# A change to a kernel

A Trainium2 kernel in Tile. Each change is traced through the code before it is run; then its result is given, and at the end why.

## The inputs

From the reference program:

~~~python
D_MODEL = 1024
BATCH = 1
SEQ = 2048
DEPTH = 1
GRID_W = 64
CTX_LEN = 256
D_MIX = D_MODEL
RET_DIM = 64
RET_WIDTH = D_MIX // 2
RET_HEADS = RET_WIDTH // RET_DIM
RWKV_DIM = 64
RWKV_WIDTH = D_MIX - RET_WIDTH
RWKV_HEADS = RWKV_WIDTH // RWKV_DIM
DECAY_LORA = 64
ICLR_LORA = 64
GATE_LORA = 128
CHUNK = 128
CONV_W = 3
N_EXPERTS = 16
EC_CAPACITY = 2
D_EXPERT = D_MODEL
ROPE_BASE = 10000.0
NORM_EPS = 1e-6
RWKV_GN_EPS = 64e-5
RET_COLS = 5 * RET_WIDTH
RWKV_SPLITS = (RWKV_WIDTH, RWKV_WIDTH, RWKV_WIDTH, DECAY_LORA, DECAY_LORA, ICLR_LORA, GATE_LORA, GATE_LORA)
RWKV_COLS = sum(RWKV_SPLITS)
D_IN = RET_COLS + RWKV_COLS
kernel_name = 'hybrid_retention_rwkv7_ecmoe_dit_layer'
_drawn_inputs = setup_inputs
def setup_inputs(seed: int = 0) -> dict:
    key = jax.random.key(seed)
    ks = jax.random.split(key, 24)
    nrm = lambda k, shape, s: s * jax.random.normal(k, shape, jnp.float32)
    L, D, W, E, F = DEPTH, D_MODEL, RWKV_WIDTH, N_EXPERTS, D_EXPERT
    return {
        'x': nrm(ks[0], (BATCH, SEQ, D), 1.0),
        'c': nrm(ks[1], (BATCH, D), 1.0),
        'ctx': nrm(ks[2], (BATCH, CTX_LEN, D), 1.0),
        'c_ctx': nrm(ks[3], (D,), 1.0),
        'w_mod': nrm(ks[4], (L, D, 6 * D), 0.5 * D ** -0.5),
        'b_mod': nrm(ks[5], (L, 6 * D), 0.02),
        'norm_gains': 1.0 + nrm(ks[6], (L, 4, D), 0.1),
        'w_in': nrm(ks[7], (L, D, D_IN), D ** -0.5),
        'rwkv_conv': jnp.array([0.3, 1.0, 0.3], jnp.float32)[None, :, None] + nrm(ks[8], (L, CONV_W, RWKV_COLS), 0.05),
        'rwkv_w0': jnp.linspace(-6.0, -1.0, W, dtype=jnp.float32) + nrm(ks[9], (L, 2, W), 0.1),
        'rwkv_w2': nrm(ks[10], (L, 2, DECAY_LORA, W), 0.5 * DECAY_LORA ** -0.5),
        'rwkv_a0': nrm(ks[11], (L, W), 0.1),
        'rwkv_a2': nrm(ks[12], (L, ICLR_LORA, W), 0.5 * ICLR_LORA ** -0.5),
        'rwkv_g2': nrm(ks[13], (L, 2, GATE_LORA, W), GATE_LORA ** -0.5),
        'rwkv_k_k': 0.85 + nrm(ks[14], (L, W), 0.05),
        'rwkv_k_a': 1.0 + nrm(ks[15], (L, W), 0.05),
        'rwkv_r_k': nrm(ks[16], (L, W), 0.1),
        'rwkv_lnx_w': 1.0 + nrm(ks[17], (L, W), 0.1),
        'rwkv_lnx_b': nrm(ks[18], (L, W), 0.02),
        'w_out': nrm(ks[19], (L, D_MIX, D), D_MIX ** -0.5),
        'w_router': nrm(ks[20], (L, D, E), D ** -0.5),
        'w_gate': nrm(ks[21], (L, E, D, F), D ** -0.5),
        'w_up': nrm(ks[22], (L, E, D, F), D ** -0.5),
        'w_down': nrm(ks[23], (L, E, F, D), F ** -0.5),
    }
def setup_inputs(seed=0):
    import zlib
    import numpy as np
    out = dict(_drawn_inputs(seed))
    spreads = {}
    factors = {'rwkv_lnx_b': 6.423}
    for name, (base, spread) in spreads.items():
        noise = np.random.default_rng([zlib.crc32(name.encode()), seed]).standard_normal(out[name].shape)
        drawn = base * np.exp(spread * noise) if base else spread * noise
        out[name] = __import__('jax').numpy.asarray(drawn.astype(out[name].dtype))
    for name, factor in factors.items():
        out[name] = (out[name] * factor).astype(out[name].dtype)
    return out
~~~

## The kernel

This version passes the check below. Parts that the changes do not touch are left out, as marked.

~~~python
from contextlib import ExitStack
import numpy as np
import concourse.bass as bass
import concourse.tile as tile
from concourse import mybir
from concourse._compat import with_exitstack
F32 = mybir.dt.float32
F32R = mybir.dt.float32r
BF16 = mybir.dt.bfloat16
I32 = mybir.dt.int32
AF = mybir.ActivationFunctionType
OP = mybir.AluOpType
AX = mybir.AxisListType
PSUM = bass.MemoryType.PSUM
D = 1024
T = 2048
TC = 256
HD = 64
W = 512
KT = 8
RET = 2560
# ... lines 22 to 24 left out
DECAY_RATE = float(np.exp(np.float32(-0.5)))
# ... lines 26 to 68 left out
def body(ctx: ExitStack, tc, a, out, scratch, stop=None, only=None):
    nc = tc.nc
    g = K()
    consts = ctx.enter_context(tc.tile_pool(name="consts", bufs=1))
    ident = consts.tile([128, 128], F32, name="ident")
# ... lines 74 to 78 left out
    w_in = a["w_in"].rearrange("l d n -> (l d) n")
# ... lines 80 to 87 left out
    def params():
        with tc.tile_pool(name="pp", bufs=2) as pool, tc.tile_pool(name="ppp", bufs=2, space=PSUM) as pps:
            raw = pool.tile([128, 128], F32, name="praw", bufs=1)
            nc.vector.memset(raw, 0.0)
            def rows(r0, src, n):
                nc.sync.dma_start(out=raw[r0:r0 + n, :], in_=src.rearrange("o (n c) -> (o n) c", c=128))
            conv = a["rwkv_conv"].rearrange("l t n -> (l t) n")
            for t in range(3):
                rows(P_CONV + 16 * t, conv[t:t + 1, 0:1664], 13)
                nc.sync.dma_start(out=raw[P_CONV + 16 * t + 13:P_CONV + 16 * t + 14, 0:64],
                                  in_=conv[t:t + 1, 1664:1728])
                rows(P_CONV + 16 * t + 14, conv[t:t + 1, 1728:1984], 2)
            w0 = a["rwkv_w0"].rearrange("l t n -> (l t) n")
            for t in range(2):
                rows(P_W0 + 4 * t, w0[t:t + 1, :], 4)
            for r0, name in ((P_A0, "rwkv_a0"), (P_KK, "rwkv_k_k"), (P_KA, "rwkv_k_a"), (P_RK, "rwkv_r_k")):
                rows(r0, a[name], 4)
            rows(P_G, gains[0:1, :], 8)
            rows(P_C, a["c"], 8)
            nc.sync.dma_start(out=raw[P_C + 8:P_C + 16, :], in_=a["c_ctx"].rearrange("(n c) -> n c", c=128))
            rows(P_B, b_mod[:, 0:2048], 16)
            pt = pps.tile([128, 128], F32, name="pt")
            nc.tensor.transpose(pt, raw, ident)
            nc.vector.tensor_copy(prm, pt[:, 0:P_N])
# ... lines 112 to 118 left out
            wv = w_mod.rearrange("(k p) n -> p k n", p=128)
            pm = pps.tile([128, 16, 2], F32, name="pm", bufs=1)
            for j in range(8):
                w = pool.tile([128, KT, 256], F32, name="wm", bufs=3)
                nc.sync.dma_start(out=w, in_=wv[:, :, 256 * j:256 * j + 256])
# ... lines 124 to 128 left out
            nc.vector.tensor_add(sh1, pm[:, 0:8, :], bb[:, 0:8, None].to_broadcast([128, 8, 2]))
            nc.vector.tensor_add(s1, pm[:, 8:16, :], bb[:, 8:16, None].to_broadcast([128, 8, 2]))
            nc.vector.tensor_scalar(s1, s1, 1.0, None, op0=OP.add)
            nc.vector.tensor_mul(s1, s1, prm[:, P_G:P_G + 8, None].to_broadcast([128, 8, 2]))
# ... lines 133 to 135 left out
    if not only:
        nc.vector.tensor_scalar(nk_k, prm[:, P_KK:P_KK + 4], -1.0, None, op0=OP.mult)
    ka1 = consts.tile([128, 4], F32, name="ka1")
    if not only:
        nc.vector.tensor_scalar(ka1, prm[:, P_KA:P_KA + 4], -1.0, 1.0, op0=OP.mult, op1=OP.add)
    eps1 = consts.tile([128, 1], F32, name="eps1")
    nc.vector.memset(eps1, EPS)
    NTOK = T + TC
    g.r, g.nkk, g.b, g.km = (scratch(n, [4, 128, NTOK]) for n in ("s_r", "s_nkk", "s_b", "s_km"))
    g.sf, g.sb = (scratch(n, [4, 128, NTOK]) for n in ("s_sf", "s_sb"))
# ... lines 146 to 151 stand in the diff
            nc.sync.dma_start(out=xt[r0:r0 + ap.shape[0], :], in_=ap)
        junk = pool.tile([128, D], F32, name="hjunk", bufs=1)
        ss = pool.tile([128, 1], F32, name="hss", bufs=6)
        nc.scalar.activation(junk[:n], xt[:n], AF.Square, accum_out=ss[:n])
        nc.scalar.activation(ss[:n], ss[:n], AF.Sqrt, scale=1.0 / D, bias=eps1[:n])
        nc.vector.reciprocal(ss[:n], ss[:n])
        nc.vector.tensor_scalar(xt[:n], xt[:n], ss[:n], None, op0=OP.mult)
        return xt
    def spread(pool, pps, tiles, n, s, hi, lo, c0):
        m = len(tiles) * n
        for k in range(KT):
            pt = pps.tile([128, 512], F32, name="ht", bufs=3)
            for i, xt in enumerate(tiles):
                nc.tensor.transpose(pt[:, i * n:(i + 1) * n], xt[:n, 128 * k:128 * k + 128], ident[:n, :n])
            h = pool.tile([128, 512], F32, name="hh", bufs=3)
            nc.scalar.activation(h[:, :m], pt[:, :m], AF.Identity, scale=s1[:, k, s:s + 1], bias=sh1[:, k, s:s + 1])
            nc.scalar.copy(out=hi[:, k, c0:c0 + m], in_=h[:, :m])
            nc.vector.tensor_sub(lo[:, k, c0:c0 + m], h[:, :m], hi[:, k, c0:c0 + m].bitcast(F32))
    def prep_halo():
        with tc.tile_pool(name="ph", bufs=1) as pool, tc.tile_pool(name="php", bufs=1, space=PSUM) as pps:
# ... lines 172 to 174 left out
        prep_halo()
    HALOS = {511: 0, 512: 1, 1535: 2, 1536: 3}
    def u_pass(segs):
        width = sum(n + 2 for _, _, n in segs)
        with ExitStack() as es:
            big = es.enter_context(tc.tile_pool(name="ub", bufs=1))
# ... lines 181 to 187 stand in the diff
                c0 = 0
                for s, t0, n in segs:
                    src = ctx_d if s else x_d
                    for tok, col in ((t0 - 1, c0), (t0 + n, c0 + 1 + n)):
                        for i, dst in enumerate((hi, lo)):
                            hv = zero if s or tok < 0 or tok >= T else halo[:, :, i, HALOS[tok]:HALOS[tok] + 1]
                            nc.vector.tensor_copy(dst[:, :, col:col + 1], hv.bitcast(F32))
                    for o in range(0, n, 512):
                        m = min(512, n - o)
                        xs = [normed(pool, src, 128, [(0, src[t0 + o + j:t0 + o + j + 128, :])])
                              for j in range(0, m, 128)]
# ... lines 199 to 208 stand in the diff
        wv = w_in.rearrange("(k p) n -> p k n", p=128)
        NP = len(pieces)
        ntok = sum(p[2] for p in pieces)
        offs = [sum(p[2] for p in pieces[:i]) for i in range(NP)]
        def weights(*cols):
            raw = wp.tile([128, KT, 256], F32, name="wraw")
            n = 0
            for c, m in cols:
                nc.sync.dma_start(out=raw[:, :, n:n + m], in_=wv[:, :, c:c + m])
                n += m
            h = wp.tile([128, KT, 256], F32R, name="whi")
            l = wp.tile([128, KT, 256], F32R, name="wlo")
            for k in range(0, KT, 4):
                nc.scalar.copy(out=h[:, k:k + 4, :n], in_=raw[:, k:k + 4, :n])
                nc.vector.tensor_sub(l[:, k:k + 4, :n], raw[:, k:k + 4, :n], h[:, k:k + 4, :n].bitcast(F32))
            return h, l
        def col_of(s, t0):
            return T + t0 if s else t0
        base_p = tp
        def conv(w, wc, m, pi, prow, dst):
            h, l = w
            s, t0, n, c0 = pieces[pi]
            for o in range(0, n, 256):
                ps = pps.tile([128, 258], F32, name="pu", bufs=3)
                cs_ = slice(c0 + o, c0 + o + 258)
                for k in range(KT):
                    for j, (x, y) in enumerate(((h, hi), (l, hi), (h, lo))):
# ... lines 236 to 239 left out
                t1 = base_p.tile([128, 256], F32, name="cv1", bufs=2)
                nc.scalar.activation(t1[:m], ps[:m, 1:257], AF.Copy, scale=w_[1])
                t2 = base_p.tile([128, 256], F32, name="cv2", bufs=2)
                nc.vector.scalar_tensor_tensor(t2[:m], ps[:m, 0:256], w_[0], t1[:m], op0=OP.mult, op1=OP.add)
                nc.vector.scalar_tensor_tensor(d, ps[:m, 2:258], w_[2], t2[:m], op0=OP.mult, op1=OP.add)
        iclr = tp.tile([128, 4, ntok], F32, name="iclr")
        sub = ExitStack()
        tp = sub.enter_context(tc.tile_pool(name="ul", bufs=1, reuse_waits="tile"))
        lw = tp.tile([128, 2, W], F32, name="lw")
# ... lines 249 to 251 left out
        g2 = tp.tile([128, 2, W], F32, name="g2")
        nc.sync.dma_start(out=g2, in_=a["rwkv_g2"].rearrange("l t r n -> r (l t) n"))
        wt = weights((RET + 1536, 128), (RET + 1664, 64))
        for pi, (s, t0, n, _) in enumerate(pieces):
            tw = tp.tile([128, 512], F32, name="tw", bufs=2)
# ... lines 257 to 260 left out
            for hp in range(4):
                cs_ = slice(128 * hp, 128 * hp + 128)
                for d, dst in enumerate((g.sf, g.sb)):
# ... lines 264 to 266 left out
                    sg = tp.tile([128, 512], F32, name="sg", bufs=3)
# ... lines 268 to 275 left out
        wt = weights((RET + 1728, 256))
        for pi, (s, t0, n, _) in enumerate(pieces):
            if s:
                continue
            for d in range(2):
                sg = tp.tile([128, 512], F32, name="sg", bufs=3)
                conv(wt, 128 * d, 128, pi, 14 + d, sg)
                nc.scalar.activation(sg[:, :n], sg[:, :n], AF.Sigmoid)
                for j in range(0, n, 128):
                    ps = pps.tile([128, 512], F32, name="pz", bufs=2)
                    nc.tensor.matmul(ps, sg[:, j:j + 128], g2[:, d, :], start=True, stop=True)
                    gt = tp.tile([128, 512], F32, name="gt", bufs=2)
                    nc.scalar.copy(out=gt, in_=ps)
                    nc.scalar.dma_start(out=g.g[d][t0 + j:t0 + j + 128, :], in_=gt)
        sub.close()
        sub = ExitStack()
        tp = sub.enter_context(tc.tile_pool(name="uk", bufs=1, reuse_waits="tile"))
# ... lines 293 to 295 left out
        for bi in range(0, 12, 2):
            wt = weights(*[(RET + base[nm] + 128 * hp, 128) for nm, hp in blocks[bi:bi + 2]])
            for j in range(2):
                nm, hp = blocks[bi + j]
                if nm == "k":
                    kms[hp] = tp.tile([128, ntok], F32, name="km", bufs=2)
                for pi, (s, t0, n, _) in enumerate(pieces):
                    if nm == "r" and s:
                        continue
                    c = col_of(s, t0)
                    cv = tp.tile([128, 512], F32, name="cv", bufs=2)
                    conv(wt, 128 * j, 128, pi, base[nm] // 128 + hp, cv)
                    km = kms[hp][:, offs[pi]:offs[pi] + n]
                    if nm == "k":
                        k_piece(cv[:, :n], iclr[:, hp, offs[pi]:offs[pi] + n], km, hp, c, n, tp, pps)
                    elif nm == "r":
                        nc.sync.dma_start(out=g.r[hp, :, c:c + n], in_=cv[:, :n])
                        rk = tp.tile([128, 512], F32, name="rk", bufs=2)
                        nc.vector.scalar_tensor_tensor(rk[:, :n], cv[:, :n], prm[:, P_RK + hp:P_RK + hp + 1], km,
                                                       op0=OP.mult, op1=OP.mult)
# ... lines 316 to 319 left out
                        nc.vector.tensor_copy(dots[:, t0 // 128:t0 // 128 + n // 128, 2 * hp:2 * hp + 2],
                                              ps[:, :n // 128, :])
                    else:
                        ps = pps.tile([128, 4, 128], F32, name="pz", bufs=2)
                        for i in range(n // 128):
                            nc.tensor.transpose(ps[:, i, :], cv[:, 128 * i:128 * i + 128], ident)
                        vt = tp.tile([128, 4, 128], F32, name="gt", bufs=2)
                        nc.scalar.copy(out=vt[:, :n // 128], in_=ps[:, :n // 128])
# ... lines 328 to 368 stand in the diff
        ps = pps.tile([128, 512], F32, name="pz", bufs=2)
        nc.tensor.matmul(ps[:, :n], blk, sq[:, :n], start=True, stop=True)
        rn = tp.tile([128, 512], F32, name="rn", bufs=2)
        nc.scalar.activation(rn[:, :n], ps[:, :n], AF.Sqrt)
        nc.vector.tensor_scalar(rn[:, :n], rn[:, :n], 1e-12, None, op0=OP.max)
        nc.vector.reciprocal(rn[:, :n], rn[:, :n])
        nk = tp.tile([128, 512], F32, name="nk", bufs=2)
        nc.vector.scalar_tensor_tensor(nk[:, :n], k, nk_k[:, hp:hp + 1], rn[:, :n], op0=OP.mult, op1=OP.mult)
        nc.sync.dma_start(out=g.nkk[hp, :, c:c + n], in_=nk[:, :n])
        b = tp.tile([128, 512], F32, name="b", bufs=2)
        nc.vector.scalar_tensor_tensor(b[:, :n], nk[:, :n], -1.0, ic, op0=OP.mult, op1=OP.mult)
        nc.sync.dma_start(out=g.b[hp, :, c:c + n], in_=b[:, :n])
        t = tp.tile([128, 512], F32, name="sq", bufs=2)
        nc.vector.tensor_scalar(t[:, :n], ic, prm[:, P_KA + hp:P_KA + hp + 1], ka1[:, hp:hp + 1],
                                op0=OP.mult, op1=OP.add)
        nc.gpsimd.tensor_mul(km, t[:, :n], k)
        nc.sync.dma_start(out=g.km[hp, :, c:c + n], in_=km)
# ... lines 386 to 390 left out
    C = 64
    NB = 256
    g.y = [scratch(n, [T, W]) for n in ("s_yf", "s_yb")]
    def rwkv():
        with ExitStack() as es:
            one = es.enter_context(tc.tile_pool(name="s1", bufs=1))
            two = es.enter_context(tc.tile_pool(name="s2", bufs=2))
            pps = es.enter_context(tc.tile_pool(name="sp", bufs=1, space=PSUM))
            sc = one.tile([128, 642], F32, name="scan")
            nc.sync.dma_start(out=sc, in_=a["c_scan"])
# ... lines 401 to 457 stand in the diff
                ab = one.tile([128, 2, 2, 8, C], F32, name="ab")
                st.rb = two.tile([128, 2, 2, 8, C], F32, name="rb")
                nz = 1 if is_ctx else 2
                for q in range(2):
                    for m in range(2):
                        for hh in range(2):
                            ps = pps.tile([128, 4, 128], F32, name="pA", bufs=2)
                            p = slice(64 * hh, 64 * hh + 64)
                            for s in range(4):
                                nc.tensor.matmul(ps[:, s, 0:64 * nz], bkv[p, s, m, q, :],
                                                 av[p, s, 2 * m + q, 0:nz, :], start=True, stop=True)
                            for z, dst in ((0, ab), (1, st.rb))[:nz]:
                                nc.vector.tensor_mul(dst[:, q, m, hh:8:2, :], ps[:, :, 64 * z:64 * z + 64],
                                                     mask[:, None, 64 * z:64 * z + 64].to_broadcast([128, 4, 64]))
                at = one.tile([128, 2, 4, 128], F32, name="at")
                for m in range(2):
                    ps = pps.tile([128, 4, 128], F32, name="pt", bufs=1)
# ... lines 475 to 487 stand in the diff
                        r0 = 64 * q + 32 * b2
                        src = ab[r0:r0 + 32, q].rearrange("p m h (y z t) -> p t y z (m h)", y=2, z=2)[:, :, b2]
                        src = rev(src)
                        nc.vector.transpose(out=xp[r0:r0 + 32].rearrange("p t j -> p (t j)"), in_=src)
                ma = one.tile([128, 16, 16], F32, name="ma")
                rj = (lambda x: x[:, :, ::-1]) if d else (lambda x: x)
                nc.vector.tensor_scalar(ma, rj(xp[:, :, 0:16]), half[:, 0:1], None, op0=OP.mult)
                nc.vector.scalar_tensor_tensor(ma, rj(xp[:, :, 16:32]), half[:, 1:2], ma, op0=OP.mult, op1=OP.add)
                dm = one.tile([128, 16, 16], F32, name="dm")
                nc.gpsimd.tensor_copy(dm, eye.rearrange("p (t j) -> p t j", j=16))
                for j in range(15):
                    tmp = one.tile([128, 256], F32, name="dtmp", bufs=2)
                    tv = tmp[:, 0:(15 - j) * (j + 1)].rearrange("p (t c) -> p t c", c=j + 1)
                    sh = [128, 15 - j, j + 1]
                    nc.gpsimd.tensor_mul(tv, ma[:, j + 1:16, j:j + 1].to_broadcast(sh),
                                         dm[:, j:j + 1, 0:j + 1].to_broadcast(sh))
                    nc.gpsimd.tensor_add(dm[:, j + 1:16, 0:j + 1], dm[:, j + 1:16, 0:j + 1], tv)
# ... lines 505 to 511 stand in the diff
                        for dst, view in ((Dt, "p z t j -> p t z j"), (Dn, "p z t j -> p j z t")):
                            o = dst[r0:r0 + 32].rearrange("p u (y z t) -> p t y z u", y=2, z=2)[:, :, b2]
                            i_ = dx[r0:r0 + 32].rearrange(view)
                            nc.vector.transpose(out=rev(o), in_=i_[:, :, :, ::-1] if d else i_)
                xn = one.tile([128, 16, C], F32, name="xn")
                for q in range(2):
                    p = slice(64 * q, 64 * q + 64)
                    nc.gpsimd.tensor_mul(xn[p], ab[p, q].rearrange("p m h t -> p (m h) t"),
                                         off[p, None, :].to_broadcast([64, 16, 64]))
                def units(fn, evac):
                    for m in range(2):
                        ps = pps.tile([128, 8, C], F32, name="pD", bufs=2)
# ... lines 524 to 527 left out
                H = [slice(0, 64), slice(64, 128)]
                qt = one.tile([128, 16, C], F32, name="qt")
                units(lambda ps, q, m, h: nc.tensor.matmul(ps[H[q], h, :], xn[H[q], 8 * m + h, :],
                                                           Dn[H[q], 8 * m + h, :], start=True, stop=True),
                      lambda ps, m: nc.scalar.copy(out=qt[:, 8 * m:8 * m + 8, :], in_=ps))
                y = Dt
                for it in range(3):
                    yn = one.tile([128, 16, C], F32, name="hy", bufs=2)
                    units(lambda ps, q, m, h: nc.tensor.matmul(ps[H[q], h, :], qt[H[q], 8 * m + h, :],
                                                               y[H[q], 8 * m + h, :], start=True, stop=True),
# ... lines 538 to 544 stand in the diff
                      lambda ps, m: nc.scalar.copy(out=f0[:, 8 * m:8 * m + 8, :], in_=ps))
                def put_u(ps, m):
                    for q in range(2):
# ... lines 548 to 554 stand in the diff
                        for s in range(4):
                            for hh in range(2):
                                nc.tensor.matmul(ps[H[hh], m, s, :], at[H[q], m, s, 64 * hh:64 * hh + 64],
                                                 y[H[q], 8 * m + 2 * s + hh, :], start=True, stop=True)
                    nc.scalar.copy(out=st.pt[:, q:4:2], in_=ps)
                return st
            pc = pps.tile([128, 3, 2, 4, C], F32, name="pC", bufs=1)
            def chain(st, store, last):
                d = st.d
                H = [slice(0, 64), slice(64, 128)]
                hc = lambda h: slice(64 * h, 64 * h + 64)
                by_hh = lambda x: x.rearrange("p (s h t) -> p h s t", h=2, t=C)
                pus, pys, pz = (pc[:, 0, 0], pc[:, 1, 0]), (pc[:, 1, 1], pc[:, 2, 0]), pc[:, 0, 1]
                o2 = (1, 0) if d else (0, 1)
                for m in o2:
                    for q in o2:
                        c = 2 * m + q
                        z = Z[d]
                        if z is not None:
                            for h in range(8):
                                s, hh = h // 2, h % 2
                                nc.tensor.matmul(pus[hh][H[q], s, :], st.pt[H[hh], c, s, :], z[H[hh], s, :],
                                                 start=True, stop=True)
                            for hh in range(2):
                                uv = by_hh(st.uv[H[q], q, m, :])[:, hh]
                                nc.vector.tensor_add(uv, pus[hh][H[q]], uv)
                        if not (last and c == (0 if d else 3)):
                            for h in range(8):
                                s, hh = h // 2, h % 2
                                nc.tensor.matmul(pz[H[hh], s, :], st.bkt[:, q, m, s, 64 * hh:64 * hh + 64],
                                                 st.uv[:, q, m, hc(h)], start=True, stop=True)
                            zn = one.tile([128, 4, C], F32, name=f"z{d}", bufs=3)
                            wb = st.w[:, :, c:c + 1].to_broadcast([128, 4, C])
                            if z is None:
                                nc.vector.tensor_mul(zn, pz, wb)
                            else:
                                zt = one.tile([128, 4, C], F32, name="zt", bufs=2)
                                nc.vector.tensor_add(zt, pz, z)
                                nc.vector.tensor_mul(zn, zt, wb)
                            Z[d] = zn
                        if not st.ctx:
                            for h in range(8):
                                s, hh = h // 2, h % 2
                                o = pys[hh][H[q], s, :]
                                nc.tensor.matmul(o, st.r[H[hh], s, c, :], z[H[hh], s, :], start=True, stop=False)
# ... lines 600 to 606 stand in the diff
            jobs = []
            for i in range(9):
                for d in range(2):
                    if i == 0:
                        t0, col = T, T
                        y0 = None
                    else:
                        t0 = col = NB * (8 - i) if d else NB * (i - 1)
# ... lines 615 to 623 stand in the diff
        return
    g.mod = scratch("s_mod", [4, D])
    def mod_rows():
        with tc.tile_pool(name="mr", bufs=2) as pool, tc.tile_pool(name="mrp", bufs=1, space=PSUM) as pps:
            ones = pool.tile([128, 1], F32, name="ones", bufs=1)
            nc.vector.memset(ones, 1.0)
            for j in range(4):
                acc = pool.tile([128, D], F32, name="macc")
                for k in range(KT):
                    w = pool.tile([128, D], F32, name="mw", bufs=3)
                    nc.sync.dma_start(out=w, in_=w_mod[128 * k:128 * k + 128, 2048 + D * j:2048 + D * j + D])
                    if k == 0:
                        nc.gpsimd.tensor_scalar(acc, w, g.cs[:, k:k + 1], None, op0=OP.mult)
                    else:
                        t = pool.tile([128, D], F32, name="mt")
                        nc.gpsimd.tensor_scalar(t, w, g.cs[:, k:k + 1], None, op0=OP.mult)
                        nc.gpsimd.tensor_add(acc, acc, t)
                row = pool.tile([1, D], F32, name="mrow")
                bm = pool.tile([1, D], F32, name="mb")
                nc.sync.dma_start(out=bm, in_=b_mod[:, 2048 + D * j:2048 + D * j + D])
# ... lines 644 to 648 left out
    if only and only != "s":
        csl = consts.tile([128, KT], F32, name="csil")
        raw = consts.tile([8, 128], F32, name="craw")
        nc.sync.dma_start(out=raw, in_=a["c"].rearrange("o (n c) -> (o n) c", c=128))
        with tc.tile_pool(name="dbg", bufs=1, space=PSUM) as pps:
            pt = pps.tile([128, 8], F32, name="dbgp")
            nc.tensor.transpose(pt, raw, ident[:8, :8])
            nc.scalar.activation(csl, pt, AF.Sigmoid)
            nc.vector.tensor_mul(csl, csl, pt)
        g.cs = csl
        d_ = scratch("s_dots", [128, 128])
# ... lines 660 to 663 left out
    g.x1, g.h2 = scratch("s_x1", [T, D]), scratch("s_h2", [T, D])
    NT = T // 128
    logits = consts.tile([128, NT, 16], F32, name="logits")
    def bcast(ap, n):
        return bass.AP(tensor=ap.tensor, offset=ap.offset, ap=[[0, 128], [1, n]])
    def out_phase():
        with ExitStack() as es:
            one = es.enter_context(tc.tile_pool(name="o1", bufs=1))
            two = es.enter_context(tc.tile_pool(name="o2", bufs=2))
            pps = es.enter_context(tc.tile_pool(name="op", bufs=1, space=PSUM))
            H = [slice(0, 64), slice(64, 128)]
# ... lines 675 to 685 left out
            rows = {}
            for name, src in (("gt", g.mod[0:1, :]), ("sh2", g.mod[1:2, :]), ("sc2", g.mod[2:3, :]),
                              ("gpm", gains[1:2, :]), ("gpf", gains[2:3, :])):
                rows[name] = (two.tile([128, D], F32, name="lat") if name[0] == "g" and name != "gt" else
                              one.tile([128, D], F32, name="row_" + name))
                nc.sync.dma_start(out=rows[name], in_=bcast(src, D))
            for name, src in (("lnw", a["rwkv_lnx_w"]), ("lnb", a["rwkv_lnx_b"])):
                rows[name] = one.tile([128, W], F32, name="row_" + name)
# ... lines 694 to 699 left out
            wh = one.tile([128, KT, D], F32R, name="woh")
            wl = one.tile([128, KT, D], F32R, name="wol")
            for k in range(KT):
                raw = two.tile([128, D], F32, name="lat")
# ... lines 704 to 706 left out
            def kv(S, k, v, d, name, bufs):
# ... lines 708 to 736 left out
            for i in range(NT):
                r0 = 128 * i
                u = two.tile([128, RET], F32, name="ret")
# ... lines 740 to 753 left out
                    ps = pps.tile([128, 4, 128], F32, name="pt", bufs=1)
# ... lines 755 to 765 left out
                    ps = pps.tile([128, 4, 128], F32, name="ps", bufs=2)
# ... lines 767 to 770 left out
                for d in range(2):
                    S = Sb[i] if d else Sf
                    py = pps.tile([128, 2, 512], F32, name="py", bufs=1)
# ... lines 774 to 825 left out
                    ps = pps.tile([128, 4, 128], F32, name="pt", bufs=1)
# ... lines 827 to 853 left out
                hT = one.tile([128, KT, 128], F32, name="junk")
                for j in range(2):
                    ps = pps.tile([128, 4, 128], F32, name="pt", bufs=1)
# ... lines 857 to 874 left out
    CAP = 256
    def moe_phase():
        with ExitStack() as es:
# ... lines 878 to 881 left out
            with tc.tile_pool(name="tk", bufs=1) as one, tc.tile_pool(name="tkp", bufs=1, space=PSUM) as pps:
# ... lines 883 to 900 left out
                    ps = pps.tile([16, 4, 128], F32, name="pr", bufs=2)
# ... lines 902 to 944 left out
                cum = one.tile([128, 256], F32, name="tcum")
# ... lines 946 to 957 left out
                    ps = pps.tile([128, 128], F32, name="pr", bufs=2)
# ... lines 959 to 961 left out
    def experts(es, aux, pos, slots):
        wp = es.enter_context(tc.tile_pool(name="ew", bufs=4))
        hp_ = es.enter_context(tc.tile_pool(name="eh", bufs=5))
        two = es.enter_context(tc.tile_pool(name="e2", bufs=2))
        pps = es.enter_context(tc.tile_pool(name="ep", bufs=1, space=PSUM))
# ... lines 967 to 969 left out
        def split(src, shape):
            raw = wp.tile([128, 2048], F32, name="ewr")
# ... lines 972 to 980 left out
        def choose(e):
# ... lines 982 to 987 left out
            st.hi = two.tile([128, KT, CAP], F32R, name="xh")
            st.lo = two.tile([128, KT, CAP], F32R, name="xl")
# ... lines 990 to 1017 left out
        st = choose(0)
        for e in range(E_):
            hh = two.tile([128, KT, CAP], F32R, name="hh", bufs=1)
            hl = two.tile([128, KT, CAP], F32R, name="hl", bufs=1)
            for j in range(4):
                wg = split(gate_w[:, e, :, 256 * j:256 * j + 256], (KT, 256))
                wu = split(up_w[:, e, :, 256 * j:256 * j + 256], (KT, 256))
                for i in range(2):
# ... lines 1026 to 1029 left out
                    sg = two.tile([128, CAP], F32, name="sg")
                    nc.scalar.activation(sg, pg, AF.Silu)
                    pu = pps.tile([128, CAP], F32, name="pu", bufs=2)
# ... lines 1033 to 1058 left out
    def final():
        with tc.tile_pool(name="fp", bufs=4) as pool, tc.tile_pool(name="f1", bufs=1) as one:
# ... lines 1061 to 1084 left out
def kernel(**inputs):
# ... lines 1086 to 1089 left out
    for name in INS:
        arr = np.ascontiguousarray(inputs[name])
        arrays[f"in_{name}_dram"] = arr
        args[name] = nc.dram_tensor(f"in_{name}_dram", arr.shape, mybir.dt.from_np(arr.dtype),
                                    kind="ExternalInput").ap()
    for name, arr in CONSTS.items():
        arrays[f"const_{name}_dram"] = arr
        args["c_" + name] = nc.dram_tensor(f"const_{name}_dram", arr.shape, mybir.dt.from_np(arr.dtype),
                                           kind="ExternalInput").ap()
# ... lines 1099 to 1105 left out
~~~

## The check

Each version is built for the chip and then run in the instruction-level simulator with its race detector on. The run must end, and the outputs must be finite and agree with the reference within bounds. A version can fail by a data race, a semaphore race, a deadlock, NaN or inf, wrong values, a read of memory that it has not written, or a refusal by the build. The simulator fills memory that was never written with NaN and refuses most reads of bytes that still belong to an earlier tile. Tile gives a tile its slot at its first write; tiles of one tag take their slots in the order in which the code first writes them, while other ready work may be reordered; a deadlock over slots is found when the kernel is built. The race detector takes semaphore waits and drains, with what follows from them, as order. Queue order serves between TensorE's matmuls and transposes, except in the row-tile case below; on another engine it does not order a compute instruction's write after an earlier compute instruction's read, whatever the distance. It also counts as data races, when nothing orders them, two engines on one PSUM bank and 32-partition quadrant, reads included; two matmuls from different row tiles of one tiling mode into one bank and quadrant; and two Pool instructions in which different Q7 cores both read or both write the same 16 partitions, the cores being counted from each operand's start partition. A wait on an engine's compute instruction covers its earlier compute instructions. Most reads of SBUF or PSUM bytes last written under another tensor's name are refused, padding included.

## Change 1, to the kernel above

~~~diff
--- before.py
+++ after.py
@@ -146,6 +146,7 @@
     g.v = scratch("s_v", [NTOK, W])
     g.g = [scratch(n, [T, W]) for n in ("s_gf", "s_gb")]
     g.ret = scratch("s_ret", [NTOK, RET])
+    g.hT = scratch("s_hT", [NTOK // 128, 128, 2, KT, 128], F32R)
     def normed(pool, src, n, rows):
         xt = pool.tile([128, D], F32, name="hx", bufs=6)
         for r0, ap in rows:
@@ -181,7 +182,6 @@
             hi = big.tile([128, KT, width], F32R, name="hi")
             lo = big.tile([128, KT, width], F32R, name="lo")
             pieces = []
-            tiles = []
             with tc.tile_pool(name="uh", bufs=1) as pool, tc.tile_pool(name="uhp", bufs=1, space=PSUM) as pps:
                 zero = pool.tile([128, KT, 1], F32, name="zero")
                 nc.vector.memset(zero, 0.0)
@@ -199,10 +199,13 @@
                         spread(pool, pps, xs, 128, s, hi, lo, c0 + 1 + o)
                         pieces.append((s, t0 + o, m, c0 + o))
                         for j in range(0, m, 128):
-                            tiles.append((s, t0 + o + j, c0 + o + j + 1))
+                            n_ = ((T if s else 0) + t0 + o + j) // 128
+                            cj = c0 + o + j + 1
+                            for i, x in enumerate((hi, lo)):
+                                nc.gpsimd.dma_start(out=g.hT[n_, :, i], in_=x[:, :, cj:cj + 128])
                     c0 += n + 2
-            u_cols(es, hi, lo, pieces, tiles)
-    def u_cols(es, hi, lo, pieces, tiles):
+            u_cols(es, hi, lo, pieces)
+    def u_cols(es, hi, lo, pieces):
         wp = es.enter_context(tc.tile_pool(name="uw", bufs=2))
         tp = es.enter_context(tc.tile_pool(name="ut", bufs=1))
         pps = es.enter_context(tc.tile_pool(name="up", bufs=1, space=PSUM))
@@ -328,41 +331,6 @@
                         nc.scalar.dma_start(out=g.v[c:c + n, 128 * hp:128 * hp + 128].rearrange(
                             "(i p) c -> p i c", p=128), in_=vt[:, :n // 128])
         sub.close()
-        sub = ExitStack()
-        tp = sub.enter_context(tc.tile_pool(name="ur", bufs=1, reuse_waits="tile"))
-        rope = tp.tile([128, T // 128, 128], F32, name="rope")
-        nc.sync.dma_start(out=rope, in_=a["c_rope"])
-        for j in range(10):
-            wt = weights((256 * j, 256))
-            kind = "qkvgg"[j // 2]
-            for s, t0, c0 in tiles:
-                if s and kind not in "kv":
-                    continue
-                ps = pps.tile([128, 256], F32, name="pu", bufs=3)
-                for k in range(KT):
-                    for i, (x, y) in enumerate(((hi, wt[0]), (hi, wt[1]), (lo, wt[0]))):
-                        nc.tensor.matmul(ps, x[:, k, c0:c0 + 128], y[:, k, :],
-                                         start=(k == 0 and i == 0), stop=(k == KT - 1 and i == 2))
-                u = tp.tile([128, 256], F32, name="u", bufs=3)
-                if kind in "qk" and not s:
-                    i = t0 // 128
-                    p4 = ps.rearrange("p (h z d) -> p h z d", h=4, z=2)
-                    t1 = tp.tile([128, 4, 2, 32], F32, name="rp1", bufs=2)
-                    cosb = rope[:, i, None, 0:64].to_broadcast([128, 4, 64])
-                    nc.vector.tensor_mul(t1.rearrange("p h z d -> p h (z d)"),
-                                         ps.rearrange("p (h d) -> p h d", h=4), cosb)
-                    t2 = tp.tile([128, 4, 2, 32], F32, name="rp2", bufs=2)
-                    for z in range(2):
-                        nc.vector.tensor_mul(t2[:, :, z, :], p4[:, :, 1 - z, :],
-                                             rope[:, i, None, 64 + 32 * z:96 + 32 * z].to_broadcast([128, 4, 32]))
-                    nc.gpsimd.tensor_add(u, t1.rearrange("p h z d -> p (h z d)"), t2.rearrange("p h z d -> p (h z d)"))
-                elif kind == "g":
-                    nc.scalar.activation(u, ps, AF.Silu)
-                else:
-                    nc.scalar.copy(out=u, in_=ps)
-                c = col_of(s, t0)
-                nc.sync.dma_start(out=g.ret[c:c + 128, 256 * j:256 * j + 256], in_=u)
-        sub.close()
     def k_piece(k, ic, km, hp, c, n, tp, pps):
         sq = tp.tile([128, 512], F32, name="sq", bufs=2)
         nc.scalar.activation(sq[:, :n], k, AF.Square, scale=prm[:, P_KK + hp:P_KK + hp + 1])
@@ -401,57 +369,51 @@
             masks = [sc[:, 0:128], sc[:, 128:256]]
             offs = [sc[:, 256:320], sc[:, 320:384]]
             half, eye = sc[:, 384:386], sc[:, 386:642]
-            start = one.tile([128, 1024], F32, name="start")
+            start = one.tile([128, 512], F32, name="start")
             nc.vector.memset(start, 1.0)
             nc.vector.memset(start.rearrange("p (n t) -> p n t", t=C)[:, :, 0:1], 0.0)
-            DD = []
-            for i in range(2):
-                pair = []
-                for n in ("D", "Dt"):
-                    t = one.tile([128, 16, 64], F32, name=f"{n}{i}")
-                    nc.gpsimd.memset(t, 0.0)
-                    pair.append(t)
-                DD.append(pair)
+            Dn, Dt = (one.tile([128, 16, 64], F32, name=n) for n in ("D", "Dt"))
+            nc.gpsimd.memset(Dn, 0.0)
+            nc.gpsimd.memset(Dt, 0.0)
             Z = [None, None]
-            def pre(n, d, col, rows, is_ctx):
+            def pre(d, col, rows, is_ctx):
                 st = K()
                 mask, off = masks[d], offs[d]
                 rev = (lambda x: x[:, ::-1]) if d else (lambda x: x)
                 e_all, e_before, e_end = ((slice(0, 64), slice(1, 65), 0) if d else (slice(1, 65), slice(0, 64), 64))
                 st.d, st.ctx = d, is_ctx
-                def load(name, src):
-                    x = one.tile([128, 4, NB], F32, name="l" + name)
-                    nc.sync.dma_start(out=x, in_=src[:, :, col:col + NB].rearrange("h p t -> p h t"))
-                    return x.rearrange("p h t -> p (h t)")
-                sg = load("s", (g.sf, g.sb)[d])
-                nk, b, km = load("n", g.nkk), load("b", g.b), load("k", g.km)
-                st.uv = two.tile([128, 2, 2, W], F32, name="uv")
-                for q in range(2):
-                    for m in range(2):
-                        c = 2 * m + q
-                        nc.sync.dma_start(out=st.uv[64 * (1 - q):64 * (1 - q) + 64, q, m, :],
-                                          in_=rows[64 * c:64 * c + 64, :])
-                cum = one.tile([128, 1024], F32, name="cum")
-                nc.vector.tensor_tensor_scan(rev(cum), start, rev(sg), 0.0, OP.mult, OP.add)
+                def load(src, x):
+                    nc.sync.dma_start(out=x.rearrange("p (h t) -> p h t", h=4),
+                                      in_=src[:, :, col:col + NB].rearrange("h p t -> p h t"))
+                    return x
+                def new(name):
+                    return one.tile([128, 1024], F32, name=name)
+                sg = load((g.sf, g.sb)[d], new("ls"))
+                ar = two.tile([128, 2, 1024], F32, name="ar")
+                load(g.nkk, ar[:, 0])
+                b, km = load(g.b, new("lb")), load(g.km, new("lk"))
+                if not is_ctx:
+                    load(g.r, ar[:, 1])
+                cum = new("cum")
+                for i in range(2):
+                    h5 = slice(512 * i, 512 * i + 512)
+                    nc.vector.tensor_tensor_scan(rev(cum[:, h5]), start, rev(sg[:, h5]), 0.0, OP.mult, OP.add)
                 e = one.tile([128, 16, 65], F32, name="e")
                 nc.vector.memset(e[:, :, 64 - e_end:65 - e_end], 1.0)
                 cv = cum.rearrange("p (n t) -> p n t", t=C)
                 nc.scalar.activation(e[:, :, e_all], cv, AF.Exp, scale=-DECAY_RATE)
-                e3 = one.tile([128, 16, C], F32, name="e3")
-                nc.scalar.activation(e3, cv, AF.Exp, scale=DECAY_RATE)
+                nc.scalar.activation(cv, cv, AF.Exp, scale=DECAY_RATE)
                 st.w = two.tile([128, 4, 4], F32, name="w")
                 nc.vector.tensor_copy(st.w.rearrange("p s c -> p (s c)"), e[:, :, e_end])
                 v16 = lambda x: x.rearrange("p (n t) -> p n t", t=C)
-                ar = two.tile([128, 2, 16, C], F32, name="ar")
-                nc.vector.tensor_mul(ar[:, 0], v16(nk), e[:, :, e_before])
+                nc.vector.tensor_mul(v16(ar[:, 0]), v16(ar[:, 0]), e[:, :, e_before])
                 if not is_ctx:
-                    r = load("r", g.r)
-                    nc.gpsimd.tensor_mul(ar[:, 1], v16(r), e[:, :, e_all])
-                st.r = ar[:, 1].rearrange("p (s c) t -> p s c t", c=4)
-                av = ar.rearrange("p z (s c) t -> p s c z t", c=4)
+                    nc.gpsimd.tensor_mul(v16(ar[:, 1]), v16(ar[:, 1]), e[:, :, e_all])
+                st.r = ar[:, 1].rearrange("p (s c t) -> p s c t", c=4, t=C)
+                av = ar.rearrange("p z (s c t) -> p s c z t", c=4, t=C)
                 bk = one.tile([128, 8, 4, C], F32, name="bk")
                 v4 = lambda x: x.rearrange("p (n z t) -> p n z t", z=2, t=C)
-                e34 = e3.rearrange("p (n z) t -> p n z t", z=2)
+                e34 = v4(cum)
                 nc.vector.tensor_mul(bk[:, :, 0:4:3, :], v4(b), e34)
                 nc.gpsimd.tensor_mul(bk[:, :, 1:3, :], v4(km), e34)
                 bkv = bk.rearrange("p (s m) (q y) t -> p s m q (y t)", m=2, q=2)
@@ -475,13 +437,6 @@
                     for s in range(4):
                         nc.tensor.transpose(ps[:, s, :], av[:, s, 2 * m:2 * m + 2, 0, :], ident)
                     nc.scalar.copy(out=at[:, m], in_=ps)
-                st.bkt = two.tile([128, 2, 2, 4, 128], F32, name="bkt")
-                for q in range(2):
-                    for m in range(2):
-                        ps = pps.tile([128, 4, 128], F32, name="pt", bufs=1)
-                        for s in range(4):
-                            nc.tensor.transpose(ps[:, s, :], bkv[:, s, m, q, :], ident)
-                        nc.scalar.copy(out=st.bkt[:, q, m], in_=ps)
                 xp = one.tile([128, 16, 32], F32, name="xp")
                 for q in range(2):
                     for b2 in range(2):
@@ -505,7 +460,6 @@
                 dx = one.tile([128, 2, 16, 16], F32, name="dx")
                 for i in range(2):
                     nc.vector.tensor_scalar(dx[:, i], dm, half[:, i:i + 1], None, op0=OP.mult)
-                Dn, Dt = DD[n % 2]
                 for q in range(2):
                     for b2 in range(2):
                         r0 = 64 * q + 32 * b2
@@ -538,7 +492,20 @@
                           lambda ps, m: nc.vector.tensor_add(yn[:, 8 * m:8 * m + 8, :], ps,
                                                              Dt[:, 8 * m:8 * m + 8, :]))
                     y = yn
-                f0 = one.tile([128, 16, C], F32, name="f0")
+                st.bkt = one.tile([128, 2, 2, 4, 128], F32, name="bkt")
+                for q in range(2):
+                    for m in range(2):
+                        ps = pps.tile([128, 4, 128], F32, name="pt", bufs=1)
+                        for s in range(4):
+                            nc.tensor.transpose(ps[:, s, :], bkv[:, s, m, q, :], ident)
+                        nc.scalar.copy(out=st.bkt[:, q, m], in_=ps)
+                st.uv = one.tile([128, 2, 2, W], F32, name="uv")
+                for q in range(2):
+                    for m in range(2):
+                        c = 2 * m + q
+                        nc.sync.dma_start(out=st.uv[64 * (1 - q):64 * (1 - q) + 64, q, m, :],
+                                          in_=rows[64 * c:64 * c + 64, :])
+                f0 = one.tile([128, 16, C], F32, name="qt")
                 hc = lambda h: slice(64 * h, 64 * h + 64)
                 units(lambda ps, q, m, h: nc.tensor.matmul(ps[H[q], h, :], ab[H[1 - q], q, m, h, :],
                                                            st.uv[H[1 - q], q, m, hc(h)], start=True, stop=True),
@@ -548,7 +515,7 @@
                         nc.scalar.copy(out=st.uv[H[q], q, m, :], in_=ps[H[q]].rearrange("p h t -> p (h t)"))
                 units(lambda ps, q, m, h: nc.tensor.matmul(ps[H[q], h, :], y[H[q], 8 * m + h, :],
                                                            f0[H[q], 8 * m + h, :], start=True, stop=True), put_u)
-                st.pt = two.tile([128, 4, 4, C], F32, name="ptt")
+                st.pt = one.tile([128, 4, 4, C], F32, name="ptt")
                 for q in range(2):
                     ps = pps.tile([128, 2, 4, C], F32, name="pD", bufs=2)
                     for m in range(2):
@@ -600,7 +567,7 @@
                                 nc.tensor.matmul(o, st.rb[:, q, m, h, :], st.uv[:, q, m, hc(h)],
                                                  start=False, stop=True)
                     if not st.ctx:
-                        yo = one.tile([128, W], F32, name="yo", bufs=3)
+                        yo = one.tile([128, W], F32, name="yo", bufs=2)
                         for hh in range(2):
                             nc.scalar.copy(out=by_hh(yo)[:, hh], in_=pys[hh])
                         nc.sync.dma_start(out=store[128 * m:128 * m + 128, :], in_=yo)
@@ -615,9 +582,13 @@
                         y0 = g.y[d][t0:t0 + NB, :]
                     rows = g.v[t0:t0 + NB, :]
                     jobs.append((d, col, rows, y0, i == 0, i == 8))
-            for n, (d, col, rows, y0, is_ctx, last) in enumerate(jobs):
-                st = pre(n, d, col, rows, is_ctx)
-                chain(st, y0, last)
+            prev = None
+            for d, col, rows, y0, is_ctx, last in jobs + [(None,) * 6]:
+                if prev:
+                    chain(*prev)
+                prev = None
+                if d is not None:
+                    prev = (pre(d, col, rows, is_ctx), y0, last)
     if not only or only == "s":
         rwkv()
     if stop == "s":
~~~

### Trace

1. The diff, hunk by hunk.
 - New DRAM scratch `g.hT`, shape [18, 128, 2, 8, 128], F32R.
 - `u_pass` drops the `tiles` list.
 - After each `spread`, `u_pass` issues two Pool-queue DMAs per 128 tokens, from `hi` and `lo` into `g.hT[n_, :, i]`. `u_cols` loses its `tiles` argument.
 - The last block of `u_cols` is removed: pool `ur`, `rope`, the ten `weights((256 * j, 256))` trips, the matmuls into tag `pu`, and the store to `g.ret`.
 - In `rwkv`, `start` shrinks to 512 columns, and `DD` becomes one pair `Dn`, `Dt`. Loads of nkk and r go straight into `ar`, the scan runs in two halves, and `e3` becomes `cum` in place.
 - `st.bkt` and `st.uv` move later and into pool `one`. `f0` takes tag `qt`, `ptt` moves to `one`, and `yo` goes from 3 bufs to 2.
 - The job loop is rewritten around `prev`.

2. `g.hT` indices. For a main-sequence tile, `n_ = (0 + t0 + o + j) // 128` runs from 0 to 15. For context it is 2048 // 128 = 16 and 2176 // 128 = 17. The scratch has 2304 / 128 = 18 entries, so the last index fits.
 The source is `x[:, :, cj:cj + 128]` with `cj = c0 + o + j + 1`. For c0 = 0, o = 0 these are columns 1, 129, 257 and 385, the columns that `spread` wrote from `c0 + 1 + o`. Source and destination each have 128 × 8 × 128 elements in the same order. The deleted tuple held the same column number.

3. Is the DMA legal for its engine? The Trainium skill's page on DMA says that a float32r destination always casts and that casting belongs to GpSimd. The code issues `nc.gpsimd.dma_start`, and both ends are F32R. Whether `scratch` accepts a third argument stands in left-out lines. The DMA reads SBUF bytes written by ScalarE (`hi`) and VectorE (`lo`), and Tile tracks both accesses and makes the waits.

4. Scan halves. `cum` has 1024 columns, h × 256 + t. Half 0 covers columns 0:512 and half 1 covers 512:1024, eight blocks of 64 each. `start` is 0 at columns 0, 64, ..., 448. Forward, column 512 meets `start[0] = 0`, and the old 1024-wide pattern was 0 there too. In reverse, half 1 begins at column 1023 and resets after each 64 elements, so every block has its own reset. The initial 0.0 adds nothing. The values stay the same.

5. In-place `cum`. `e[:, :, e_all]` is computed from `cv` first, and `nc.scalar.activation(cv, cv, AF.Exp, scale=DECAY_RATE)` comes second. Does another reader still want the raw sum? The later reader is `e34 = v4(cum)`, which wants the exponential. The write after the first read is a tracked dependency, so Tile orders it.

6. `ar`. `load(g.nkk, ar[:, 0])` writes 1024 columns, then VectorE multiplies by `e[:, :, e_before]` in place. `ar[:, 1]` is loaded and multiplied only when `not is_ctx`. For the context jobs `nz = 1`, the matmul reads `av[..., 0:nz, :]`, and the chain reads `st.r` only under `if not st.ctx`. The unwritten half is never read. The `at` transposes take index 0 only.

7. One `Dn`/`Dt` pair serves both directions. Could a direction leave stale entries for the other? For q, b2 the rows are `r0 = 64 * q + 32 * b2`, and the write selects `[:, :, b2]` of y with all of z, t and u: 32 columns for each of 16 units. `rev` only reverses t. Both directions fill the same 32 × 32 diagonal blocks completely, and the rest keeps the memset zeros. The reads of job n finish before the transposes of job n+1 by tracked dependency, so the stale-value question closes.

8. Single-buffered tags. The loop gives: trip 0, `prev` None, pre(0). Trip 1, chain(0) then pre(1). A middle trip i, chain(i-1) then pre(i). The final tuple has d = None, so only chain(17) runs. The written order is pre, chain, pre, chain, so `uv`, `bkt` and `ptt` with one slot each are last read in chain(i-1) before their first write in pre(i). No cycle over slots forms. `f0` under tag `qt` is first written after the three trips that read `qt`, and both are [128, 16, C].
 `bk` is now read later, by the moved `bkt` transposes, still ahead of the next `bk` write. `uv` loads rows `64 * (1 - q)` before `f0` reads `H[1 - q]`, and `put_u` fills `H[q]`.

9. Space. In `rwkv`, `uv` and `bkt` lose an 8 KiB slot each, `ptt` loses 4 KiB, the second D pair loses 8 KiB and `start` loses 2 KiB. `ar` keeps its 8 KiB size, the separate nkk, r and `e3` tiles disappear, and nothing printed grows. In `u_cols` a pool is removed.

10. The removed block. Who writes `g.ret` now? The only printed store was `nc.sync.dma_start(out=g.ret[c:c + 128, 256 * j:256 * j + 256], in_=u)`. It covered j = 0..9 over columns 0..2559; rows 2048..2303 received only k and v. The declaration `g.ret = scratch("s_ret", [NTOK, RET])` stays. No `+` line stores to `g.ret`, and none reads `g.hT`. The whole diff contains no replacement for the matmuls with `w_in` columns 0 to 2559.

11. Is `g.ret` still consumed? `out_phase` makes `u = two.tile([128, RET], F32, name="ret")` for each of 16 trips and has a helper `def kv(S, k, v, d, name, bufs)` for the retention state. The lines that fill them are left out, but they are unchanged, and the 2560-wide tile named `ret` matches this scratch alone. `CONSTS` still supplies `c_rope`, but nothing printed reads it. The first retention load therefore takes bytes of `s_ret` that no instruction wrote.

12. How does that show? Unwritten memory is filled with NaN by the simulator, so those DMA reads touch never-written DRAM in trip 0. They would be met at the read or, if the fill travels, as NaN in the scores. Finite wrong values are not expected, since the fill is NaN.

13. Weighing. The recurrence rewrite holds on the printed lines, and the new stores to `g.hT` are in range and tracked. The missing writer of `g.ret` is certain on every schedule, because no instruction produces it. The forecast is a read of never-written memory in `out_phase`, with NaN as the nearest alternative label. The structure reads as an unfinished move of the retention projection rather than a marked stub.

Verdict before the run: it reads memory that it has not written, or goes out of bounds (chance of passing: 3 in 100).

### Result

The version produced NaN or inf.

~~~text
NonfiniteError: s_ret_270 has 327680 nan elements, 100%
~~~

## Trying a fix

Steps 10 and 11 found this fault. The 327680 NaN elements of `s_ret_270` are 128 × 2560, one row tile of `g.ret`, whose printed store the change deleted. The projection must be supplied again; computing it from `g.hT`, which nothing reads, keeps the move out of `u_cols`.

~~~diff
--- before.py
+++ after.py
@@ -590,4 +590,53 @@
                 if d is not None:
                     prev = (pre(d, col, rows, is_ctx), y0, last)
+    def ret_proj():
+        with tc.tile_pool(name="rj", bufs=2) as pool, tc.tile_pool(name="rjp", bufs=3, space=PSUM) as pps:
+            wv = w_in.rearrange("(k p) n -> p k n", p=128)
+            rope = pool.tile([128, T // 128, 128], F32, name="rope", bufs=1)
+            nc.sync.dma_start(out=rope, in_=a["c_rope"])
+            for n0 in (0, 9):
+                xs = []
+                for n in range(n0, n0 + 9):
+                    xt = pool.tile([128, 2, KT, 128], F32R, name="rx", bufs=9)
+                    nc.gpsimd.dma_start(out=xt, in_=g.hT[n])
+                    xs.append((n, xt))
+                for j in range(10):
+                    kind = "qkvgg"[j // 2]
+                    raw = pool.tile([128, KT, 256], F32, name="rraw")
+                    nc.sync.dma_start(out=raw, in_=wv[:, :, 256 * j:256 * j + 256])
+                    wh = pool.tile([128, KT, 256], F32R, name="rwh")
+                    wl = pool.tile([128, KT, 256], F32R, name="rwl")
+                    for k in range(0, KT, 4):
+                        nc.scalar.copy(out=wh[:, k:k + 4, :], in_=raw[:, k:k + 4, :])
+                        nc.vector.tensor_sub(wl[:, k:k + 4, :], raw[:, k:k + 4, :], wh[:, k:k + 4, :].bitcast(F32))
+                    for n, xt in xs:
+                        s = n >= T // 128
+                        if s and kind not in "kv":
+                            continue
+                        ps = pps.tile([128, 256], F32, name="pu")
+                        for k in range(KT):
+                            for i, (x, y) in enumerate(((0, wh), (0, wl), (1, wh))):
+                                nc.tensor.matmul(ps, xt[:, x, k, :], y[:, k, :],
+                                                 start=(k == 0 and i == 0), stop=(k == KT - 1 and i == 2))
+                        u = pool.tile([128, 256], F32, name="u", bufs=3)
+                        if kind in "qk" and not s:
+                            p4 = ps.rearrange("p (h z d) -> p h z d", h=4, z=2)
+                            t1 = pool.tile([128, 4, 2, 32], F32, name="rp1")
+                            cosb = rope[:, n, None, 0:64].to_broadcast([128, 4, 64])
+                            nc.vector.tensor_mul(t1.rearrange("p h z d -> p h (z d)"),
+                                                 ps.rearrange("p (h d) -> p h d", h=4), cosb)
+                            t2 = pool.tile([128, 4, 2, 32], F32, name="rp2")
+                            for z in range(2):
+                                nc.vector.tensor_mul(t2[:, :, z, :], p4[:, :, 1 - z, :],
+                                                     rope[:, n, None, 64 + 32 * z:96 + 32 * z].to_broadcast([128, 4, 32]))
+                            nc.gpsimd.tensor_add(u, t1.rearrange("p h z d -> p (h z d)"),
+                                                 t2.rearrange("p h z d -> p (h z d)"))
+                        elif kind == "g":
+                            nc.scalar.activation(u, ps, AF.Silu)
+                        else:
+                            nc.scalar.copy(out=u, in_=ps)
+                        nc.sync.dma_start(out=g.ret[128 * n:128 * n + 128, 256 * j:256 * j + 256], in_=u)
+    if not only:
+        ret_proj()
     if not only or only == "s":
         rwkv()
~~~

`ret_proj` writes every column of rows 0..2047 and k and v of the context rows, as the deleted block did. Its tiles take about 135 KiB per partition and three PSUM banks, in pools closed before `rwkv` opens its own. The new risks are the F32R load by a Pool-queue DMA feeding matmuls, and a fault in the rewritten `rwkv` that the NaN hid. Step 8's written order of pre and chain speaks against the second, so a pass is likely. Chance of passing: 80 in 100.

The patched version passed the check.

The patched version passed the check, which bears out the missing producer as the fault, and the patch cures it; it was not run on a chip. `ret_proj` reads `g.hT` outside `u_cols`, so the change's move out of `u_cols` is kept; its call stands ahead of `rwkv`. The ten weight chunks are loaded and split once for each of the two groups of nine tiles. The recurrence hunks passed together, and none was tested alone.

## Why change 1 failed

The deciding rule is that every byte of scratch that a later phase reads needs an instruction that writes it first; a `scratch` declaration supplies none. The rule comes from the code and from the check's NaN fill. Before the change the last block of `u_cols` wrote the retention rows ahead of `out_phase`.

A chip would be harmed too: the failing code leaves `s_ret` at whatever HBM held, so the retention half would be wrong (not run).

The trace in hindsight. The cause was right, but the kind was only half right. Step 13 words the forecast as "a read of never-written memory in `out_phase`" and ranks NaN as the alternative, while the checker reported NaN. Step 10 decided it, by finding no writer of `g.ret`, and step 12 named the read as one way it could show.

Step 11 rested on left-out lines for the load and for "`CONSTS` still supplies `c_rope`", and step 12 for "trip 0". The message's count supports the load's size, but not which trip made it.

The failing run does not test the rewritten recurrence. The patched version leaves those lines as the change made them and passes, which agrees with steps 4 to 8.

To carry over. When a change removes a store to memory that later code still reads, search for another writer of those bytes ahead of each remaining reader; a new buffer that is stored but never read suggests that the replacement is missing.
